# A change to a kernel

A Trainium2 kernel in Tile. Each change is traced through the code before it is run; then its result is given, and at the end why.

## The inputs

From the reference program:

~~~python
D_MODEL = 1024
BATCH = 1
SEQ = 1024
DEPTH = 1
N_HEADS_A = 4
HEAD_QK = 64
HEAD_V = 2 * HEAD_QK
ATTN_WIDTH = N_HEADS_A * HEAD_V
Q_BLOCK = 128
CONV_WIDTH = 512
CONV_KERNEL = 31
Q_COLS = N_HEADS_A * 2 * HEAD_QK
K_COLS = N_HEADS_A * 2 * HEAD_QK
V_COLS = ATTN_WIDTH
GLU_COLS = 2 * CONV_WIDTH
GATE_COLS = 2 * D_MODEL
IN_COLS = Q_COLS + K_COLS + V_COLS + GLU_COLS + GATE_COLS
D_FF = ((8 * D_MODEL + 3 * 256 - 1) // (3 * 256)) * 256
N_BUCKETS = 32
MAX_EXACT = 16
MAX_DISTANCE = 128
EPS = 1e-6
NEG_INF = -1e30
kernel_name = 'hybrid_diffattn_conformer_adaln_block'
_first_inputs = setup_inputs
_narrow_inputs = setup_inputs
~~~

The reference program's inputs, by name, type and shape:

~~~text
x: float32 [1, 1024, 1024]
c: float32 [1, 1024]
w_ada: float32 [1, 1024, 6144]
b_ada: float32 [1, 6144]
norm1_g: float32 [1, 1024]
norm2_g: float32 [1, 1024]
final_g: float32 [1024]
w_in: float32 [1, 1024, 4608]
lambda_q1: float32 [1, 64]
lambda_k1: float32 [1, 64]
lambda_q2: float32 [1, 64]
lambda_k2: float32 [1, 64]
rel_bias: float32 [32, 4]
attn_sub_g: float32 [1, 128]
w_o_attn: float32 [1, 512, 1024]
conv_w: float32 [1, 31, 512]
conv_b: float32 [1, 512]
conv_ln_g: float32 [1, 512]
conv_ln_b: float32 [1, 512]
w_o_conv: float32 [1, 512, 1024]
b_o_conv: float32 [1, 1024]
w_out: float32 [1, 1024, 1024]
w_ffn_in: float32 [1, 1024, 5632]
w_ffn_out: float32 [1, 2816, 1024]
~~~

## The kernel

This version passes the check below. Parts that the changes do not touch are left out, as marked.

~~~python
import math
from contextlib import ExitStack
from functools import partial
import concourse.bass as bass
import concourse.tile as tile
from concourse import mybir
from concourse.masks import make_identity
from concourse._compat import with_exitstack
F32 = mybir.dt.float32
F32R = mybir.dt.float32r
AF = mybir.ActivationFunctionType
ALU = mybir.AluOpType
AX = mybir.AxisListType
P = 128
S = 1024
D = 1024
KD = D // P
KH = KD // 2
# ... lines 19 to 23 left out
NFF = DFF // P
# ... lines 25 to 27 left out
HB = 512
# ... lines 29 to 63 left out
OCH = False
WA = (0, 0, 0, 0, 4, 4, 5, 5, 7)
AO = (0, 0, 1, 0, 0, 0, 2, 0)
AW = ((1, 0, 0, 1, 0, 7, 3, 0), (0, 0, 0, 0, 0, 0, 0, 0))
NWB = 10
# ... lines 69 to 72 left out
GP = 3
# ... lines 74 to 81 left out
O_CB = 72
O_LNG = 76
# ... lines 84 to 89 left out
def tile_hybrid_block(ctx: ExitStack, tc: tile.TileContext, xT, vecs, cvec, lamv, relb, bsel, bmask, jrev,
# ... lines 91 to 110 left out
    V, A, T, G = Engine(nc.vector), Engine(nc.scalar), Engine(nc.tensor), nc.gpsimd
# ... lines 112 to 115 left out
    wp = ctx.enter_context(tc.tile_pool(name="wp", bufs=2))
    tp = ctx.enter_context(tc.tile_pool(name="tp", bufs=4))
    sp = ctx.enter_context(tc.tile_pool(name="sp", bufs=NSLOT))
    dp = ctx.enter_context(tc.tile_pool(name="dp", bufs=1, space=bass.MemoryType.DRAM))
    def slot(name, dt=F32):
        return sp.tile([P, S], dt, tag="s4", name=name)
    def t2(name, dt=F32):
        return tp.tile([P, HB], dt, tag="t2", name=name)
# ... lines 124 to 128 left out
    def hf_sl(hf):
        return slice(hf * HB, (hf + 1) * HB)
    def split_hi(dst, src, scale=1.0):
        return A.activation(dst, src, AF.Copy, scale=scale)
    def split(hi, lo, src):
        split_hi(hi, src)
        V.tensor_tensor(out=lo, in0=src, in1=hi.bitcast(F32), op=ALU.subtract)
    def modulate(hi, lo, tmp, x, rstd, scale, shift):
        V.scalar_tensor_tensor(out=tmp, in0=x, scalar=scale, in1=rstd, op0=ALU.mult, op1=ALU.mult)
        A.activation(hi, tmp, AF.Identity, bias=shift)
        V.scalar_tensor_tensor(out=lo, in0=tmp, scalar=shift, in1=hi.bitcast(F32), op0=ALU.add, op1=ALU.subtract)
    class Weights:
        def __init__(self, src, n, name):
            self.src, self.n, self.name = src, n, name
        def load(self):
            self.raw = wp.tile([P, D], F32, tag="wraw", name=f"wr_{self.name}")
            if len(self.src.shape) == 3:
                k = self.src.shape[0]
                nc.sync.dma_start(self.raw[:, :self.n].rearrange("p (a n) -> p a n", a=k),
                                  self.src.rearrange("a p n -> p a n"))
            else:
                nc.sync.dma_start(self.raw[:, :self.n], self.src)
        def high(self):
            self.hi = wp.tile([P, D], F32R, tag="whi", name=f"wh_{self.name}")
            split_hi(self.hi[:, :self.n], self.raw[:, :self.n])
        def low(self):
            self.lo = wp.tile([P, D], F32R, tag="wlo", name=f"wl_{self.name}")
            V.tensor_tensor(out=self.lo[:, :self.n], in0=self.raw[:, :self.n], in1=self.hi.bitcast(F32)[:, :self.n],
                            op=ALU.subtract)
# ... lines 158 to 175 left out
    def sum_squares(st, m, src, n=KD, dve=False, one=False):
        sq = t2("sq")[:, 0:st.shape[-1]]
        if dve:
            last = V.tensor_tensor(out=sq, in0=src, in1=src, op=ALU.mult)
        else:
            last = A.activation(sq, src, AF.Square)
# ... lines 182 to 190 left out
    def rstd_from(pss, scale, after=None, new=None):
        if after is not None:
            table("natural_log", after)
        rs = []
        for ps in pss:
            r = (new or t2)("rstd")[:, 0:ps.shape[-1]]
            rs.append(r)
            lns = A.activation(r, ps, AF.Ln, bias=eps, scale=scale)
        with tc.issue_after(lns.ins):
            for r in rs:
                A.activation(r, r, AF.Exp, scale=-0.5)
        return rs
    def col(g, k):
        return cols[:, g * KD + k:g * KD + k + 1]
    def ada_sum(g, k, ch, run=lambda f, *a, **kw: f(*a, **kw)):
        i = g * KD + k
        run(V.tensor_tensor_reduce, out=ch, in0=ch, in1=crow, scale=1.0, scalar=bada[:, i:i + 1], op0=ALU.mult,
            op1=ALU.add, accum_out=col(g, k))
# ... lines 209 to 213 left out
    def ada_fetch(pool, tag, bufs=1):
# ... lines 215 to 218 left out
    def ada_step(pool, n=1, fixed=False):
        for _ in range(n):
            if ada_in:
                (g, k), ch, tag = ada_in.pop(0)
                if fixed:
                    with tc.issue_after(V.last.ins):
                        ada_sum(g, k, ch)
                else:
                    ada_sum(g, k, ch)
                if pool is not None:
                    ada_fetch(pool, *tag)
    def conv_steps(p, n):
        cv.append(u[p])
        cw = O_CW + p * CONV
        bias = vec[:, O_CB + p:O_CB + p + 1]
        def tap(s):
            return vec[:, cw + CONV - 1 - s:cw + CONV - s]
        for a in range(S - n, -1, -n):
            src = u[p]
# ... lines 238 to 270 left out
    bsum = small[:, 12:12 + KH]
# ... lines 272 to 279 left out
        V.tensor_scalar(out=bada[:, g * KD:(g + 1) * KD], in0=bada[:, g * KD:(g + 1) * KD], scalar1=1.0, scalar2=None,
                        op0=ALU.add)
# ... lines 282 to 293 left out
        return psG.tile([P, HB], F32, tag="G", name=name)
    with tc.tile_pool(name="psS", bufs=2, space=bass.MemoryType.PSUM) as psS, \
            tc.tile_pool(name="psT", bufs=2, space=bass.MemoryType.PSUM) as psT:
        def bankT(name):
            return psT.tile([P, HB], F32, tag="T", name=name)
        def rms_stat(get, dve=False):
# ... lines 300 to 336 left out
        with tc.tile_pool(name="st", bufs=2) as st:
# ... lines 338 to 362 left out
                    raw = wp.tile([P, D], F32, tag="wraw", name="wqk")
# ... lines 364 to 382 left out
            for j in range(2):
                pe(T.matmul, bcs[j], ones[0:1, :], crow[0:1, hf_sl(j)], start=True, stop=True)
# ... lines 385 to 388 left out
            for k in range(KD):
                sq = t2("sq")
                sqs.append(sq)
                act(A.activation, sq, xs[k], AF.Square)
                if k in KS:
                    j = KS.index(k)
                    act(A.activation, crow[:, hf_sl(j)], bcs[j], AF.Silu)
                if 0 < k < KD - 1:
                    vec_(V.tensor_tensor, out=sqs[0], in0=sqs[0], in1=sq, op=ALU.add)
# ... lines 398 to 404 left out
            act(A.activation, r0, ps, AF.Ln, bias=eps, scale=1.0 / D)
            act(A.activation, r0, r0, AF.Exp, scale=-0.5)
# ... lines 407 to 410 left out
            hs = hf_sl(0)
            def xn(k):
                if k < KD:
                    vec_(V.tensor_tensor, out=xs[k], in0=xs[k], in1=r0, op=ALU.mult)
            def lo0(k):
                vec_(V.tensor_tensor, out=hlo[k][:, hs], in0=xs[k], in1=hhi[k].bitcast(F32)[:, hs], op=ALU.subtract)
# ... lines 417 to 421 left out
            for k in range(KD):
                act(A.activation, xs[k], xs[k], AF.Identity, bias=col(0, k), scale=col(1, k))
# ... lines 424 to 426 left out
                if k % 2 == 0 and k + 2 < KD:
                    wvr.append(wv_load(k + 2))
# ... lines 429 to 445 left out
                vt = [(slice(t * P, (t + 1) * P), vps[t // 2][:, hf_sl(t % 2)]) for t in range(4)]
# ... lines 447 to 453 left out
                for i in range(QS[k - 1] if k else 0, QS[k]):
                    ks = slice(i * P, (i + 1) * P)
                    for j, w in enumerate(wqk):
                        mm3(gps[j], w[0][:, ks], w[1][:, ks], hhi[i][:, 0:HB], hlo[i][:, 0:HB], i == 0, i == KD - 1)
                for i in range(len(xs1), X1[k]):
                    xs1.append(xtile(i, 1))
            vf.extend(slot(f"vf{h}") for h in range(H))
            for t in range(4):
                evac_v(vps[t // 2][:, hf_sl(t % 2)], t)
# ... lines 463 to 468 left out
            for k in range(KD):
                ks = slice(k * P, (k + 1) * P)
                for j, w in enumerate(wqk):
                    mm3(gps[j], w[0][:, ks], w[1][:, ks], hhi[k][:, HB:S], hlo[k][:, HB:S], k == 0, k == KD - 1)
                for t in range(4, 8):
                    tcs = slice(t * P, (t + 1) * P)
                    mm3(vps[t // 2 - 2][:, hf_sl(t % 2)], hhi[k][:, tcs], hlo[k][:, tcs], wvh[k], wvl[k],
# ... lines 476 to 478 left out
            for t in range(4, 8):
                evac_v(vps[t // 2 - 2][:, hf_sl(t % 2)], t)
# ... lines 481 to 486 left out
        for j in range(2):
            V.tensor_tensor(out=lt[:, 2 * j, :], in0=lt[:, 2 * j, :], in1=lt[:, 2 * j + 1, :], op=ALU.mult)
            V.tensor_reduce(out=le[:, j:j + 1], in_=lt[:, 2 * j, :], axis=AX.X, op=ALU.add)
        A.activation(le, le, AF.Exp)
        V.tensor_tensor(out=nlam, in0=le[:, 0:1], in1=le[:, 1:2], op=ALU.subtract)
        V.tensor_scalar(out=nlam, in0=nlam, scalar1=LAM_INIT, scalar2=-1.0, op0=ALU.add, op1=ALU.mult)
        V.tensor_scalar(out=g08, in0=vec[:, O_SUBG:O_SUBG + 1], scalar1=(1.0 - LAM_INIT) * 2.0 ** -32, scalar2=None,
                        op0=ALU.mult)
# ... lines 495 to 502 left out
        V.tensor_tensor(out=bm[:H, 0:384], in0=bps[:H, 0:384], in1=bm[:H, 0:384], op=ALU.add)
# ... lines 504 to 516 left out
        class Proj:
            def __init__(self, col, begin, evac):
                self.begin, self.evac = begin, evac
                self.w = Weights(w_in[col], D, f"in{col}")
            def step(self, s):
# ... lines 522 to 527 left out
                mm3(self.ps, self.w.hi[:, ks], self.w.lo[:, ks], hhi[k][:, hf_sl(hf)], hlo[k][:, hf_sl(hf)],
# ... lines 529 to 531 left out
        def copy_half(ps, t, hf):
            A.activation(t[:, hf_sl(hf)], ps, AF.Copy)
# ... lines 534 to 545 left out
        def lin_proj(p):
            def begin():
                u.append(slot(f"u{p}"))
# ... lines 549 to 555 left out
        def ga_proj(m):
            def begin():
                y.append(slot(f"y{m}"))
# ... lines 559 to 565 left out
        def project(n):
            for _ in range(n):
# ... lines 568 to 570 left out
                if i + 1 < len(work):
                    nxt = work[i + 1].w
                    if s_ == WL[0]:
                        nxt.load()
                    if s_ == WL[1]:
                        nxt.high()
                    if s_ == WL[2]:
                        nxt.low()
                work[i].step(s_)
                pos[:] = (i, s_ + 1) if s_ < 2 * KD - 1 else (i + 1, 0)
        class Softmax:
            def __init__(self, h, i, qk):
                self.h, self.i, self.qk, self.n = h, i, qk, (i + 1) * P
                st = tp.tile([P, 16], F32, tag="mn", name="mn", bufs=4)
                self.mn, self.ls = st[:, 0:4], st[:, 4:6]
# ... lines 586 to 588 left out
            def scores(self, j, ps):
                q, kd, kl = self.qk[0][j], self.qk[1][j], self.qk[2][j]
                qs = slice(self.i * P, (self.i + 1) * P)
                for c0 in range(0, self.n, HB):
                    cs = slice(c0, min(self.n, c0 + HB))
                    T.matmul(ps[:, cs], q[:, qs], kd[:, cs], start=True, stop=False)
                    T.matmul(ps[:, cs], q[:, qs], kl[:, cs], start=False, stop=True)
            def softmax(self, j, ps, e):
                mn, n, w0 = self.mn, self.n, self.w0
                init = mn[:, 2 + j:3 + j] if self.i >= 2 else 3.0e38
                V.tensor_tensor_reduce(out=ps[:, w0:n], in0=ps[:, w0:n], in1=self.bw, scale=1.0, scalar=init,
                                       op0=ALU.add, op1=ALU.min, accum_out=mn[:, j:j + 1])
                A.activation(e[:, :n], ps[:, :n], AF.Exp, bias=mn[:, j:j + 1], scale=-1.0,
                             accum_out=self.ls[:, j:j + 1])
            def run(self, j):
                mn, w0 = self.mn, self.w0
                if self.n > HB:
# ... lines 606 to 610 left out
                    self.es.append(e)
                elif j == 0:
                    pt = psS.tile([P, S], F32, tag="S", name="sc")
                    et = wt.tile([P, S], F32, tag="e", name="e", bufs=4)
                    pss = [pt[:, hf_sl(j)] for j in range(2)]
                    self.es = [et[:, hf_sl(j)] for j in range(2)]
# ... lines 617 to 623 left out
        def weights(es, ls, n):
            V.reciprocal(ls, ls)
            if n >= E2A:
                V.tensor_tensor(out=ls[:, 1:2], in0=ls[:, 1:2], in1=nlam, op=ALU.mult)
                A.activation(es[1][:, :n], es[1][:, :n], AF.Copy, scale=ls[:, 1:2])
            else:
                V.tensor_scalar(out=es[1][:, :n], in0=es[1][:, :n], scalar1=ls[:, 1:2], scalar2=nlam, op0=ALU.mult,
                                op1=ALU.mult)
            V.scalar_tensor_tensor(out=es[0][:, :n], in0=es[0][:, :n], scalar=ls[:, 0:1], in1=es[1][:, :n],
                                   op0=ALU.mult, op1=ALU.add)
            return es[0]
        def turn(jp, t, ws):
            last = t == jp
            wps = bankT("wps")
            for kb in (2 * t, 2 * t + 1):
                for qi in range(2):
# ... lines 640 to 642 left out
                    if last and kb == 2 * jp + 1:
                        c0 = 2 * P
                    T.transpose(wps[:, c0:c0 + P], ws[qi][:, kb * P:(kb + 1) * P], ident)
            n = 3 * P if last else 4 * P
            th, tl = (wt.tile([P, n], F32R, tag=f"wt{n}", name=nm, bufs=2 if last else 6) for nm in ("wth", "wtl"))
# ... lines 648 to 662 left out
        class Norm:
            sc = 2.0 ** (10 - 7 - 64)
            def __init__(self, h, hf):
                self.af = aT[h][:, hf_sl(hf)]
            def square(self):
                self.sq = t2("asq")
                A.activation(self.sq, self.af, AF.Square, scale=2.0 ** -5)
            def rsqrt(self):
# ... lines 671 to 673 left out
                A.activation(self.r, self.ps, AF.Ln, bias=eps64, scale=self.sc)
                A.activation(self.r, self.r, AF.Exp, scale=-0.5)
                self.last = A.activation(self.sq, self.r, AF.Square)
            def newton(self):
                V.scalar_tensor_tensor(out=self.sq, in0=self.ps, scalar=heps, in1=self.sq, op0=ALU.add, op1=ALU.mult)
                A.activation(self.sq, self.sq, AF.Copy, bias=1.5, scale=-0.5 * self.sc)
            def scale(self):
                V.tensor_tensor(out=self.r, in0=self.r, in1=self.sq, op=ALU.mult)
                V.scalar_tensor_tensor(out=self.r, in0=self.ps, scalar=SQ_MAX, in1=self.r, op0=ALU.is_lt, op1=ALU.mult)
                V.scalar_tensor_tensor(out=self.af, in0=self.af, scalar=g08, in1=self.r, op0=ALU.mult, op1=ALU.mult)
        conv_pool.append(wt)
# ... lines 685 to 687 left out
        for h in range(H):
            aT.append(slot(f"a{h}"))
            vh = slot(f"vh{h}", F32R)
            vl = slot(f"vl{h}", F32R)
# ... lines 692 to 702 left out
            def C_(n):
                if n and convs:
                    ntaps[0] += n
                    with tc.issue_after(V.last.ins):
# ... lines 707 to 714 left out
            def T_(jp, *ts):
                for t in ts:
                    tw.setdefault(jp, []).append(turn(jp, t, (wf[2 * jp], wf[2 * jp + 1])))
            def V_(jp):
                av_pair(h, jp, tw[jp], vh, vl)
            def W_(hf):
                split(vh[:, hf_sl(hf)], vl[:, hf_sl(hf)], vf[h][:, hf_sl(hf)])
            def Y_(hf, stage):
                if stage == 0:
                    nm[hf] = Norm(h, hf)
                (nm[hf].square, nm[hf].rsqrt, nm[hf].newton, nm[hf].scale)[stage]()
            def G_(stage):
                if stage == 0:
                    assert pos[0] > 4 * h + 1
                    with tc.issue_after(nm[0].last.ins):
# ... lines 730 to 732 left out
                else:
# ... lines 734 to 736 left out
                    G_.last = V.tensor_tensor(out=u[h], in0=u[h], in1=gts[h], op=ALU.mult)
                    if h < NCA:
                        convs.append(conv_steps(h, HB))
            steps = dict(F=F_, C=C_, S=S_, N=N_, T=T_, V=V_, W=W_, Y=Y_, G=G_)
            for x in PLAN[h].split():
                steps[x[0]](*[int(a) for a in x[1:].split(",")])
            gated = G_.last
# ... lines 744 to 746 left out
    with tc.tile_pool(name="ps2", bufs=6, space=bass.MemoryType.PSUM) as ps2, ExitStack() as fxs:
# ... lines 748 to 751 left out
        def bank(name):
            return ps2.tile([P, HB], F32, tag="B", name=name)
        conv_pool[0] = sx
        convs.extend(conv_steps(p, S) for p in range(NCA, NCV))
        class ConvNorm:
            def means(self):
# ... lines 758 to 760 left out
                for p in range(1, NCV):
                    V.tensor_tensor(out=acc, in0=cv[0] if p == 1 else acc, in1=cv[p], op=ALU.add)
                self.acc = acc
            def center(self):
                for hf in range(2):
                    ps = bankG("mu")
                    T.matmul(ps, ones, self.acc[:, hf_sl(hf)], start=True, stop=True)
                    mu = t2("mu")
                    A.activation(mu, ps, AF.Copy, scale=1.0 / (NCV * P))
                    for p in range(NCV):
                        cf = cv[p][:, hf_sl(hf)]
                        V.tensor_tensor(out=cf, in0=cf, in1=mu, op=ALU.subtract)
            def squares(self):
                self.sqs = []
                for hf in range(2):
                    for p in range(NCV):
                        sq = t2("csq")
                        self.last = A.activation(sq, cv[p][:, hf_sl(hf)], AF.Square)
                        if p:
                            V.tensor_tensor(out=self.sqs[hf], in0=self.sqs[hf], in1=sq, op=ALU.add)
                        else:
                            self.sqs.append(sq)
            def scales(self):
# ... lines 784 to 786 left out
                self.rs = rstd_from(pvs, 1.0 / (NCV * P), self.last)
            def finish(self):
                for p in range(NCV):
                    for hf in range(2):
                        cf = cv[p][:, hf_sl(hf)]
                        V.tensor_tensor(out=cf, in0=cf, in1=self.rs[hf], op=ALU.mult)
                for p in range(NCV):
                    ch, cl = slot(f"cvh{p}", F32R), slot(f"cvl{p}", F32R)
                    cacts.append((ch, cl))
                    A.activation(cv[p], cv[p], AF.Silu, bias=vec[:, O_LNB + p:O_LNB + p + 1],
                                 scale=vec[:, O_LNG + p:O_LNG + p + 1])
# ... lines 798 to 804 left out
        def ga(m, w, low):
            y.append(xslot(f"y{m}"))
            for hf in range(2):
                ps = (bankG if m == NGA else bank)("ga")
                gemm_half(ps, w, hacts, hf)
                A.activation(y[m][:, hf_sl(hf)], ps, AF.Sigmoid)
                advance(convs, CG[hf])
                if hf == 0:
                    low()
                    if m == NGA:
                        split_a(range(AS, H))
        def oa(m0, w, low):
            for i, m in enumerate((m0, m0 + 1)):
                for hf in range(2):
                    ps = bank("oa")
                    gemm_half(ps, [t[:, i * HB:(i + 1) * HB] for t in w], aacts, hf)
                    V.tensor_tensor(out=y[m][:, hf_sl(hf)], in0=ps, in1=y[m][:, hf_sl(hf)], op=ALU.mult)
                    advance(convs, CO[i])
                    if i == 0 and hf == 1:
                        low()
        def gc(m, w, low):
            sgcs.append(slot(f"sgc{m}"))
            for hf in range(2):
                f = stages.get((m, hf))
                if f == cn.finish:
                    low()
                    low = lambda: None
# ... lines 832 to 835 left out
                A.activation(sgcs[m][:, hf_sl(hf)], ps, AF.Sigmoid)
                advance(convs, CG[hf])
                if hf == 0:
                    low()
                ada_step(sx, AG[2 * m + hf], True)
        jobs = [(ga, m, Weights(w_in[GA + m], D, f"ga{m}")) for m in range(NGA, KD)]
        for m in range(0, KD, 2):
            i = [j[1] for j in jobs].index(m + 1) + 1
            jobs.insert(i + OAD if m + 2 < KD else len(jobs), (oa, m, Weights(w_oa[m:m + 2], D, f"oa{m}")))
        jobs.extend((gc, m, Weights(w_in[GA + KD + m], D, f"gc{m}")) for m in range(KD))
# ... lines 846 to 848 left out
        jobs[1][2].load()
        jobs[1][2].high()
        aacts = []
        def split_a(hs):
            for h in hs:
                aacts.append((slot(f"ah{h}", F32R), slot(f"al{h}", F32R)))
                split(*aacts[h], aT[h])
        split_a(range(AS))
        def run(jobs):
            for i, (job, m, w) in enumerate(jobs):
                nxt = jobs[i + 1] if i + 1 < len(jobs) else None
                if nxt and i:
                    nxt[2].load()
                    nxt[2].high()
                low = nxt[2].low if nxt else lambda: None
                if job == oc and m == 0:
                    in_order(OCH, (T, V))
                job(m, (w.hi, w.lo), low)
        yacts = []
        x1 = []
        h2acts = []
        def oc(m0, w, low):
            for i, m in enumerate((m0, m0 + 1)):
                yh = slot(f"yh{m}", F32R)
                yl = slot(f"yl{m}", F32R)
                yacts.append((yh, yl))
                for hf in range(2):
                    hs = hf_sl(hf)
                    sg = sgcs[m][:, hs]
                    ps = bank("oc")
                    gemm_half(ps, [t[:, i * HB:(i + 1) * HB] for t in w], cacts, hf)
                    V.scalar_tensor_tensor(out=sg, in0=ps, scalar=vec[:, O_BOC + m:O_BOC + m + 1],
                                           in1=sg, op0=ALU.add, op1=ALU.mult)
                    V.tensor_tensor(out=sg, in0=y[m][:, hs], in1=sg, op=ALU.add)
                    split(yh[:, hs], yl[:, hs], sg)
                    if i == 0 and hf == 1:
                        low()
                ada_step(sx, AO[m], OCH)
        class Norm2:
            def __init__(self, hf):
                self.hs = hf_sl(hf)
                self.one = hf == 0
            def add(self, m):
                self.sq = t2("sq")
                last = A.activation(self.sq, x1[m][:, self.hs], AF.Square)
                if m == 0:
                    self.acc = self.sq
                elif m < KD - 1 or self.one:
                    V.tensor_tensor(out=self.acc, in0=self.acc, in1=self.sq, op=ALU.add)
                if m == KD - 3:
                    self.last = last
            def stat(self):
                st = bankG("st2")
# ... lines 902 to 908 stand in the diff
            def shift(self, m):
                x = x1[m][:, self.hs]
                A.activation(x, x, AF.Identity, bias=col(3, m))
            def apply(self, m):
                self.scale(m)
                self.shift(m)
        norms = [Norm2(hf) for hf in range(2)]
        x1_d = dp.tile([KD, P, S], F32, name="x1_d")
        g_d = dp.tile([NFF, P, S], F32, name="g_d")
        gs_d = dp.tile([NST * 7, P, S], F32R, name="gs_d")
        acts = {}
        fx, ada_last = [], []
        def fslot(name, dt=F32):
            return fx[0].tile([P, S], dt, tag="raw", name=name, bufs=2)
        def act_block(name, j, src):
            t = slot(f"{name}_{j}", F32R)
            acts.setdefault(name, []).append(t)
            split(t[:, :HB], t[:, HB:], src)
        def apply0(m):
            norms[0].apply(m)
            act_block("A11" if m < KH else "A12", m % KH, x1[m][:, :HB])
        def wo(i, w, low):
            hf, m = divmod(i, KD)
            hs = hf_sl(hf)
            if i == 0:
                ada_step(None, len(ada_in), OCH)
                sxs.close()
                fx.append(fxs.enter_context(tc.tile_pool(name="fx", bufs=1)))
                for _ in range(2):
                    ada_fetch(fx[0], "raw", 2)
            if hf == 0:
# ... lines 940 to 945 stand in the diff
                norms[0].stat()
            V.scalar_tensor_tensor(out=x1[m][:, hs], in0=ps, scalar=col(2, m), in1=x1[m][:, hs],
# ... lines 948 to 957 stand in the diff
                for n in range(LEAD):
                    prepare(n)
        class Pair:
            PRODUCTS = (("A11", "B11", "X"), ("S1", "T1", "Z"), ("S2", "T2", "X"), ("S4", "B22", "Z"),
                        ("S3", "T3", "X"), ("A12", "B21", "Y"), ("A22", "T4", "X"))
            n = HB
            def __init__(self, i):
                self.i = i
                self.up = i % 2 == 1
                self.f = i // 2 * 2
                self.w, self.banks, self.kept = {}, {}, {}
            def shape(self, ap):
                return ap
            def raw(self, odd):
                if odd:
                    return fx[0].tile([P, D], F32, tag="raw", name="rawu", bufs=2)
                return wp.tile([P, D], F32, tag="wraw", name="rawg")
            def load(self):
                raw = []
                for n in range(2):
                    raw.append(self.raw(self.up))
                    nc.sync.dma_start(raw[n], w_fi[self.f + n + (NFF if self.up else 0)])
                (b11, b21), (b12, b22) = ((t[:, :HB], t[:, HB:]) for t in raw)
                self.b = dict(B11=b11, B21=b21, B12=b12, B22=b22)
            def source(self, name):
                b, n = self.b, self.n
                if name == "T1":
                    self.t = fx[0].tile([P, S], F32, tag="tt", name="tt", bufs=2)
                if name[0] == "T":
                    b[name] = self.shape(self.t[:, n:2 * n] if name == "T3" else self.t[:, :n])
                    x, y = dict(T1=("B12", "B11"), T2=("B22", "T1"), T3=("B22", "B12"), T4=("B21", "T2"))[name]
                    V.tensor_tensor(out=b[name], in0=b[x], in1=b[y], op=ALU.subtract)
                return b[name]
            def prepare(self, p):
                self.low(self.high(p))
            def high(self, p):
                name = self.PRODUCTS[p][1]
                src = self.b[name] if name in self.b else self.source(name)
# ... lines 996 to 1004 stand in the diff
                return acts[name]
            def product(self, p, part=None):
                an, bn, x = self.PRODUCTS[p]
                part = part or range(self.n // P)
                if part[0] == 0:
                    self.first = x not in self.banks
                first = self.first
                if first and part[0] == 0:
                    self.banks[x] = bank("f" + x.lower())
                w = self.w[bn]
                for k in part:
                    a = self.blocks(an)[k]
                    ks = slice(k * P, (k + 1) * P)
                    ls = slice(self.n + k * P, self.n + (k + 1) * P)
                    mm3(self.banks[x], w[:, ks], w[:, ls], a[:, :HB], a[:, HB:], first and k == 0,
                        k == self.n // P - 1, skip_group_check=not first)
            def keep(self, name, x):
                self.kept[name] = t2("kept" + name)
                A.activation(self.kept[name], self.banks[x], AF.Copy)
            def out(self, hf, n, x, kept=None):
                sg = hidden[self.f + n] = hidden.get(self.f + n) or slot(f"g{self.f + n}")
                sg, ps = sg[:, hf_sl(hf)], self.banks[x]
                if not self.up:
                    if kept:
                        V.tensor_tensor(out=sg, in0=ps, in1=self.kept[kept], op=ALU.add)
                    A.activation(sg, sg if kept else ps, AF.Silu)
                    return
                if kept:
                    t = self.kept[kept]
                    V.tensor_tensor(out=t, in0=ps, in1=t, op=ALU.add)
                    ps = t
                V.tensor_tensor(out=sg, in0=ps, in1=sg, op=ALU.mult)
            def evacuate(self, p):
                if p == 0:
                    self.keep("a", "X")
                elif p == 1:
                    self.keep("c", "Z")
                elif p == 2:
                    self.keep("b", "X")
                elif p == 3:
                    self.out(0, 1, "Z", "b")
                elif p == 4:
                    self.out(1, 1, "X", "c")
                    self.store(1)
                elif p == 5:
                    self.out(0, 0, "Y", "a")
                else:
                    self.out(1, 0, "X")
                    self.store(0)
            def store(self, n):
                f = self.f + n
                if self.up and f // 2 not in STR and f < NFF - 2:
                    G.dma_start(g_d[f], hidden[f])
        class Group(Pair):
            n = GP * P
# ... lines 1060 to 1065 left out
            def load(self):
                b = []
                for n in range(2):
                    raw = self.raw(self.up)
                    c0 = 2 * P * STR[0] + self.g * 2 * self.n
                    nc.sync.dma_start(raw[:, :2 * self.n], w_fo[self.m + n][:, c0:c0 + 2 * self.n])
                    t = raw[:, :2 * self.n].rearrange("p (a h n) -> p h a n", h=2, n=P)
                    b.append((t[:, 0], t[:, 1]))
                (b11, b21), (b12, b22) = b
                self.b = dict(B11=b11, B21=b21, B12=b12, B22=b22)
            def blocks(self, name):
                return gacts[self.g][name]
            def evacuate(self, p):
                hf, n, x = self.OUT[p]
                t = x1[self.m + n][:, hf_sl(hf)]
                V.scalar_tensor_tensor(out=t, in0=self.banks[x], scalar=col(5, self.m + n), in1=t, op0=ALU.mult,
                                       op1=ALU.add)
        def g_steps(i):
            a11, a21 = (hidden[2 * i][:, hf_sl(hf)] for hf in range(2))
            a12, a22 = (hidden[2 * i + 1][:, hf_sl(hf)] for hf in range(2))
            def step(name, src, x=None, y=None, op=ALU.subtract):
                def f():
                    t = src
                    if x is not None:
                        t = src if src is not None else t2("gs1")
                        V.tensor_tensor(out=t, in0=x, in1=y, op=op)
                    if name in ("A11", "S1", "S4"):
                        b = slot("gst", F32R)
                    else:
                        b = fx[0].tile([P, D], F32R, tag="wb", name="gstw", bufs=NWB - 4)
                    split_hi(b[:, :HB], t)
                    def rest():
                        V.tensor_tensor(out=b[:, HB:], in0=t, in1=b[:, :HB].bitcast(F32), op=ALU.subtract)
                        G.dma_start(gs_d[(i - STR[0]) * 7 + GB.index(name)], b)
                    return rest
                return f
            return [step("A12", a12), step("A22", a22), step("A11", a11), step("S1", None, a21, a22, ALU.add),
                    step("S3", a21, a11, a21), step("S2", a11, a22, a21), step("S4", a12, a12, a11)]
        hidden = {}
        pairs = [Pair(i) for i in range(NFF)]
        order = [(pairs[j], p) for p in (0, 5, 1, 2, 3, 4, 6) for j in range(2)]
        order += [(g, p) for g in pairs[2:] for p in range(7)]
        nblock, nfx = [0], [NWB - 4]
        def weight_block():
            n = nblock[0] % (nfx[0] + 4)
            nblock[0] += 1
            if n < nfx[0]:
                return fx[0].tile([P, D], F32R, tag="wb", name="wb", bufs=NWB - 4)
            return wp.tile([P, D], F32R, tag="whi" if n % 2 else "wlo", name="wbp")
# ... lines 1115 to 1124 stand in the diff
                    if 0 <= i - k < KH:
# ... lines 1126 to 1144 stand in the diff
            split_hi(t[:, :HB], src)
# ... lines 1146 to 1163 stand in the diff
        in_order(True, (T, V, A))
        for m in range(WA[KD], KD):
            apply0(m)
        two = pairs[:2]
        V.tensor_tensor(out=bsum, in0=cols[:, 3 * KD:3 * KD + KH], in1=cols[:, 3 * KD + KH:4 * KD], op=ALU.add)
        def products(p):
            for k in range(KH):
                for g in two:
                    g.product(p, (k,))
        def evacuations(p):
# ... lines 1174 to 1210 stand in the diff
        evacuations(6)
        prepare(16)
        nprep = 17
        gacts = {}
        x1 = []
        ORDER = [a for a, b, x in Pair.PRODUCTS]
        wanted = [(g, name, k) for g in range(NST // GP) for name in ORDER for k in range(GP)]
        def fetch_blocks(group, n):
            while n and wanted and wanted[0][0] == group:
                n -= 1
                g, name, k = wanted.pop(0)
                if GP * ORDER.index(name) + k in ((2, 3), (3, 4), (5, 6))[g]:
                    t = fx[0].tile([P, D], F32R, tag="wb", name="gbw", bufs=NWB - 4)
                else:
                    t = slot("gb", F32R)
                nc.gpsimd.dma_start(t, gs_d[(g * GP + k) * 7 + GB.index(name)])
                gacts.setdefault(g, {}).setdefault(name, []).append(t)
        def x1r():
            x1.append(slot(f"x1r{len(x1)}"))
            with tc.issue_after(T.last.ins):
                nc.sync.dma_start(x1[-1], x1_d[len(x1) - 1])
        seq = pairs + [Group(i) for i in range(NST // GP * KD // 2)]
        order += [(g, p) for g in seq[NFF:] for p in range(7)]
        late = []
        for n, (g, p) in enumerate(order):
            if n < 14:
                continue
            i = n // 7
            first = i < NFF
            if p == (1 if first else 3) and i + 2 < len(seq):
                seq[i + 2].load()
            g.product(p)
            if first and g.up and p == 4 and g.i // 2 in STR:
                late = g_steps(g.i // 2)
            lows = []
            for _ in range(2):
                if nprep < len(order) and nprep <= n + (LEAD if n < 16 else LEAD - 1 if nprep < 7 * NFF else LEAD2):
                    nfx[0] = NWB - 6 if nprep < 7 * NFF else 2
                    h = order[nprep][0]
                    lows.append(partial(h.low, h.high(order[nprep][1])))
                    nprep += 1
            if late:
                lows.append(late.pop(0)())
            g.evacuate(p)
            for f in lows:
                f()
            if first:
                if not g.up and p == 5 and ada_todo and g.i >= 4:
                    (c, k), ch = ada_todo.pop(0), slot("ada2")
                    nc.sync.dma_start(ch, w_ada[c, k])
                    ada_last.append((c, k, ch))
                if g.up and p == 2 and ada_last:
                    ada_sum(*ada_last.pop(0))
# ... lines 1264 to 1272 stand in the diff
                if i == NFF + 1 and p < 2:
                    with tc.issue_after(T.last.ins):
                        G.dma_start(g_d[NFF - 2 + p], hidden[NFF - 2 + p])
                if g.m == 2 and p == 0:
                    fetch_blocks(g.g + 1, 7)
                elif g.m == KD - 2:
                    fetch_blocks(g.g + 1, GP)
        in_order(False, (T, V, A))
        def fetch(f):
            raw = slot(f"gl{f}", F32R)
            nc.sync.dma_start(raw.bitcast(F32), g_d[f])
            return raw
        def g_split(f, raw):
            hi = slot(f"gh{f}", F32R)
            split(hi, raw, raw.bitcast(F32))
            return hi, raw
        grp = [f for f in range(NFF) if f // 2 not in STR]
        n = len(grp)
        raws = [fetch(f) for f in grp]
        g_acts = [g_split(f, raw) for f, raw in zip(grp, raws)]
        wl = []
        for q in range(0, KD, S // (n * P)):
            nm = S // (n * P)
            lo = slot("fol", F32R)
            hi = slot("foh", F32R)
            raw = wp.tile([P, D], F32, tag="wraw", name="for")
# ... lines 1299 to 1302 left out
            for i in range(nm):
                wl.append((hi[:, i * n * P:(i + 1) * n * P], lo[:, i * n * P:(i + 1) * n * P]))
        parts = (slice(0, HB), slice(HB, HB + HB // 2), slice(HB + HB // 2, S))
# ... lines 1306 to 1310 left out
        def end(hs, engine):
            sums = rest if hs == parts[-1] else [accs[hs]]
            for i, t in enumerate(sums):
                T.matmul(stf[hs], ones, t, start=(i == 0 and not rest), stop=(i == len(sums) - 1))
            r = rstd_from([stf[hs]], 1.0 / D, lasts[hs], fslot if hs != parts[-1] else None)[0]
            for m in range(KD):
                t = x1[m][:, hs]
                if weighted(hs, m):
                    engine.tensor_tensor(out=t, in0=t, in1=r, op=ALU.mult)
                else:
                    V.scalar_tensor_tensor(out=t, in0=t, scalar=fg(m), in1=r, op0=ALU.mult, op1=ALU.mult)
                (nc.scalar if m % 2 and hs == parts[-1] else nc.sync).dma_start(outT[m][:, hs], t)
        for i, hs in enumerate(parts):
            nt = hs.stop - hs.start
            stf[hs] = bankG("stf")[:, 0:nt]
            one = hs != parts[-1]
            for m in range(KD):
                ps = bank("fo")[:, 0:nt]
                for k, (ah, al) in enumerate(g_acts):
                    ks = slice(k * P, (k + 1) * P)
                    mm3(ps, wl[m][0][:, ks], wl[m][1][:, ks], ah[:, hs], al[:, hs], k == 0, k == n - 1)
                    if not one and m == KD - 1 and k == 1:
                        T.matmul(stf[hs], ones, accs[hs], start=True, stop=False)
                if i and m == EP:
                    end(parts[i - 1], G)
                t = x1[m][:, hs]
                V.scalar_tensor_tensor(out=t, in0=ps, scalar=col(5, m), in1=t, op0=ALU.mult, op1=ALU.add)
                final = KD - 1 if one else KD - NL - 1
                sq = t2("sq")[:, 0:nt] if m else bank("acc")[:, 0:nt]
                if one or m < KD - 1:
                    sqi = A.activation(sq, t, AF.Square)
                else:
                    V.tensor_tensor(out=sq, in0=t, in1=t, op=ALU.mult)
                if m == 0:
                    accs[hs] = sq
                elif one or m < KD - NL:
                    acc = sq if m == final else accs[hs]
                    V.tensor_tensor(out=acc, in0=accs[hs], in1=sq, op=ALU.add)
                    accs[hs] = acc
                else:
                    rest.append(sq)
                if m == (KD - 3 if one else KD - 2):
                    lasts[hs] = sqi
                if weighted(hs, m):
                    A.activation(t, t, AF.Copy, scale=fg(m))
# ... lines 1356 to 1371 left out
def kernel(x, c, w_ada, b_ada, norm1_g, norm2_g, final_g, w_in, lambda_q1, lambda_k1, lambda_q2, lambda_k2,
# ... lines 1373 to 1393 left out
    wada = np.ascontiguousarray(np.transpose(w_ada[0])).reshape(6, KD, P, D)
    wv = np.ascontiguousarray(w_in[0][:, 1024:1536]).reshape(KD, P, HB)
# ... lines 1396 to 1404 left out
    for n, a in named:
        arrays[f"in_{n}"] = a
        args.append(nc.dram_tensor(f"in_{n}", a.shape, mybir.dt.from_np(a.dtype), kind="ExternalInput").ap())
# ... lines 1408 to 1412 left out
    return np.ascontiguousarray(np.transpose(oT.reshape(D, S))).reshape(1, S, D)
~~~

## The check

Each version is built for the chip and then run in the instruction-level simulator with its race detector on. The run must end, and the outputs must be finite and agree with the reference within bounds. A version can fail by a data race, a semaphore race, a deadlock, NaN or inf, wrong values, a read of memory that it has not written, or a refusal by the build. The simulator fills memory that was never written with NaN and refuses most reads of bytes that still belong to an earlier tile. Tile gives a tile its slot at its first write; tiles of one tag take their slots in the order in which the code first writes them, while other ready work may be reordered; a deadlock over slots is found when the kernel is built.

## Change 1, to the kernel above

~~~diff
--- before.py
+++ after.py
@@ -902,7 +902,7 @@
                 T.matmul(st, ones, self.acc, start=True, stop=self.one)
                 if not self.one:
                     T.matmul(st, ones, self.sq, start=False, stop=True)
-                self.r = rstd_from([st], 1.0 / D, self.last)[0]
+                self.r = rstd_from([st], 1.0 / D, self.last, None if self.one else slot)[0]
             def scale(self, m):
                 x = x1[m][:, self.hs]
                 V.scalar_tensor_tensor(out=x, in0=x, scalar=col(4, m), in1=self.r, op0=ALU.mult, op1=ALU.mult)
@@ -940,6 +940,8 @@
                 x1.append(slot(f"x1_{m}"))
                 nc.sync.dma_start(x1[m], xT[m])
             low()
+            if i:
+                ada_step(fx[0], AW[(i - 1) // KD][(i - 1) % KD], OCH)
             ps = bank("wo")
             gemm_half(ps, w, yacts, hf)
             if i == KD + WS:
@@ -948,10 +950,12 @@
                                    op0=ALU.mult, op1=ALU.add)
             G.dma_start(x1_d[m][:, hs], x1[m][:, hs])
             norms[hf].add(m)
-            ada_step(fx[0], AW[hf][m], OCH)
             if hf:
                 for j in range(WA[m], WA[m + 1]):
                     apply0(j)
+            if i == 2 * KD - 1:
+                for j in range(KH - 2):
+                    weigh22(j)
             if i == 2 * KD - 2:
                 pairs[0].load()
                 pairs[1].load()
@@ -996,9 +1000,13 @@
                 w = self.w[name] = weight_block()
                 split_hi(self.shape(w[:, :self.n]), src)
                 return w, src
-            def low(self, part):
+            def low(self, part, dma=False):
                 w, src = part
                 n = self.n
+                if dma:
+                    A.activation(w[:, n:2 * n], w[:, :n].bitcast(F32), AF.Copy, scale=-1.0)
+                    G.dma_start(w[:, n:2 * n], src, accum_op=ALU.add)
+                    return
                 V.tensor_tensor(out=self.shape(w[:, n:2 * n]), in0=src, in1=self.shape(w[:, :n].bitcast(F32)),
                                 op=ALU.subtract)
             def blocks(self, name):
@@ -1115,10 +1123,10 @@
         def prepare(n):
             if n < len(order):
                 order[n][0].prepare(order[n][1])
-        def both(*ns):
+        def both(*ns, dma=False):
             parts = [(order[n][0], order[n][0].high(order[n][1])) for n in ns]
             for g, part in parts:
-                g.low(part)
+                g.low(part, dma)
         def staged(*stages):
             for i in range(KH + len(stages) - 1):
                 for k, f in enumerate(stages):
@@ -1126,19 +1134,46 @@
                         f(i - k)
         def new_block(name):
             acts[name] = [None] * KH
-        sums1 = {}
+        wide, sums1, a22s = [], [], []
+        def weigh22(j):
+            a22s.append(x1[KH + j][:, HB:])
+            A.activation(a22s[j], a22s[j], AF.Copy, scale=col(4, KH + j))
+        def weigh1(j):
+            if j % 2 == 0:
+                wide.append(slot(f"s1_{j}"))
+            sums1.append(wide[-1][:, hf_sl(j % 2)])
+            V.scalar_tensor_tensor(out=sums1[j], in0=x1[j][:, HB:], scalar=col(4, j), in1=a22s[j], op0=ALU.mult,
+                                   op1=ALU.add)
         def scale1(j):
-            for m in (j, KH + j):
-                norms[1].scale(m)
+            if j >= KH - 2:
+                weigh1(j)
+            t = sums1[j]
+            V.tensor_tensor(out=t, in0=t, in1=norms[1].r, op=ALU.mult)
             acts["S1"][j] = slot(f"S1_{j}", F32R)
-            t = sums1[j] = two[j % 2].t[:, HB:]
-            V.tensor_tensor(out=t, in0=x1[j][:, HB:], in1=x1[KH + j][:, HB:], op=ALU.add)
             A.activation(acts["S1"][j][:, :HB], t, AF.Identity, bias=bsum[:, j:j + 1])
-            for m in (j, KH + j):
-                norms[1].shift(m)
         def low1(j):
             t = acts["S1"][j]
             V.scalar_tensor_tensor(out=t[:, HB:], in0=sums1[j], scalar=bsum[:, j:j + 1],
+                                   in1=t[:, :HB].bitcast(F32), op0=ALU.add, op1=ALU.subtract)
+        def sum2(j):
+            t = sums1[j]
+            V.scalar_tensor_tensor(out=t, in0=t, scalar=bsum[:, j:j + 1], in1=x1[j][:, :HB], op0=ALU.add,
+                                   op1=ALU.subtract)
+            high("S2", j, t)
+        def sum3(j):
+            norms[1].scale(j)
+            a21 = x1[j][:, HB:]
+            V.scalar_tensor_tensor(out=a21, in0=x1[j][:, :HB], scalar=col(3, j), in1=a21, op0=ALU.subtract,
+                                   op1=ALU.subtract)
+            high("S3", j, a21)
+        def sum22(j):
+            t = a22s[j]
+            V.tensor_tensor(out=t, in0=t, in1=norms[1].r, op=ALU.mult)
+            acts["A22"][j] = slot(f"A22_{j}", F32R)
+            A.activation(acts["A22"][j][:, :HB], t, AF.Identity, bias=col(3, KH + j))
+        def low22(j):
+            t = acts["A22"][j]
+            V.scalar_tensor_tensor(out=t[:, HB:], in0=a22s[j], scalar=col(3, KH + j),
                                    in1=t[:, :HB].bitcast(F32), op0=ALU.add, op1=ALU.subtract)
         def high(name, j, src):
             t = acts[name][j] = slot(f"{name}_{j}", F32R)
@@ -1146,18 +1181,10 @@
         def low(name, j, src):
             t = acts[name][j]
             V.tensor_tensor(out=t[:, HB:], in0=src, in1=t[:, :HB].bitcast(F32), op=ALU.subtract)
-        def sums(j):
-            a11, a21, a22 = x1[j][:, :HB], x1[j][:, HB:], x1[KH + j][:, HB:]
-            V.tensor_tensor(out=a21, in0=a11, in1=a21, op=ALU.subtract)
-            V.tensor_tensor(out=a11, in0=a22, in1=a21, op=ALU.subtract)
-            high("S2", j, a11)
         def sum4(j):
             a12 = x1[KH + j][:, :HB]
-            V.tensor_tensor(out=a12, in0=a12, in1=x1[j][:, :HB], op=ALU.subtract)
+            V.tensor_tensor(out=a12, in0=a12, in1=sums1[j], op=ALU.subtract)
             high("S4", j, a12)
-        def blocks(name, get):
-            new_block(name)
-            staged(lambda j: high(name, j, get(j)), lambda j: low(name, j, get(j)))
         jobs += [(oc, m, Weights(w_oc[m:m + 2], D, f"oc{m}")) for m in range(0, KD, 2)]
         jobs.extend((wo, i, Weights(w_out[i % KD], D, f"wo{i}")) for i in range(2 * KD))
         run(jobs)
@@ -1174,37 +1201,44 @@
             for g in two:
                 g.evacuate(p)
         both(6, 7, 8, 9)
+        for j in range(KH - 2):
+            weigh1(j)
+        for t in ("T3", "T4"):
+            for g in two:
+                g.source(t)
+        pairs[2].load()
+        pairs[3].load()
         two[0].product(0)
         norms[1].stat()
+        for j in range(KH - 2, KH):
+            weigh22(j)
         two[1].product(0)
-        evacuations(0)
         new_block("S1")
         for g in two:
             g.product(5)
         staged(scale1, low1)
+        both(10, 11, dma=True)
+        evacuations(0)
         products(1)
         new_block("S2")
-        staged(sums, lambda j: low("S2", j, x1[j][:, :HB]))
+        staged(sum2, lambda j: low("S2", j, sums1[j]))
         evacuations(5)
         evacuations(1)
         products(2)
         new_block("S4")
         staged(sum4, lambda j: low("S4", j, x1[KH + j][:, :HB]))
+        both(12, 13, dma=True)
         evacuations(2)
         products(3)
-        for t in ("T3", "T4"):
-            for g in two:
-                g.source(t)
-        pairs[2].load()
-        pairs[3].load()
-        both(10, 11)
-        blocks("S3", lambda j: x1[j][:, HB:])
+        new_block("S3")
+        staged(sum3, lambda j: low("S3", j, x1[j][:, HB:]))
         evacuations(3)
         for g in two:
             g.product(4)
-        both(12, 13)
-        blocks("A22", lambda j: x1[KH + j][:, HB:])
-        evacuations(4)
+        two[0].evacuate(4)
+        new_block("A22")
+        staged(sum22, low22)
+        two[1].evacuate(4)
         for g in two:
             g.product(6)
         both(14, 15)
@@ -1264,9 +1298,10 @@
                 if i == NFF - 2 and p == 5:
                     fetch_blocks(0, 4)
                 if i == NFF - 1:
-                    fetch_blocks(0, GP)
-                    if p >= 5:
+                    if p == 0:
                         x1r()
+                        x1r()
+                    fetch_blocks(0, GP if p else 1)
             else:
                 if p in (3, 5) and len(x1) < KD:
                     x1r()
~~~

### Trace

1. Hunks in order.
 - `Norm2.stat`: for `norms[1]`, `r` moves from tag `t2` to an `s4` slot.
 - `wo`: `ada_step` moves from the end of trip i to the start of trip i+1; `weigh22(0)` and `weigh22(1)` are added at i = 15.
 - `low`: a DMA accumulate variant. `both`: a `dma` argument.
 - S1, S2, S3, S4, A22 are recomputed through `weigh*`, `scale1`, `sum2`, `sum3`, `sum22`; two wide `s4` tiles appear.
 - The top-level sequence is reordered: T3, T4 and the loads of pairs 2 and 3 come earlier, `evacuations(0)` later.
 - Tail: two `x1r()` at p = 0 of the last pair.

2. `ada_step` move. Old counts in the first half were 1,0,0,1,0,7,3,0 after i = 0..7. New: `AW[(i - 1) // KD][(i - 1) % KD]` gives the same counts at i = 1..8. The skipped one, after i = 15, is `AW[1][7] = 0`. Are the columns ready for `apply0`? `WA` starts it at m = 3 of the second half, i = 11, later than i = 8. `fx[0]` exists from i = 0, and the `raw` tiles are loaded by `pairs[1]` only at i = 14. This closes.

3. `weigh22(0)` and `weigh22(1)` at i = 15. They scale `x1[4]` and `x1[5]`, upper half, in place. Those halves were finished at i = 12 and 13, squared by `add`, and sent by `G.dma_start(x1_d[m][:, hs], ...)`, all earlier in the code, so Tile orders the overwrite after those reads. `a22s` is bound before `run(jobs)`. `weigh22(2)` and `weigh22(3)` touch `x1[6]` and `x1[7]` after `norms[1].stat()`; their squares are taken too. `apply0` touches only the lower halves.

4. Algebra by hand for j = 0. `sums1[0] = x1[0]*c4 + a22s[0]`, times `r`, plus `bsum` is A21 + A22 = S1. `sum2` gives S1 − A11 = S2, leaving A11 in place. `sum4` gives A12 − S2. `sum3` gives (A11 − c3) − x·c4·r = A11 − A21. `sum22` gives a22·c4·r, with c3 added in `high` and in `low22`. Index order: `weigh1(0)`, `weigh1(1)`, then 2 and 3 inside `scale1`, each after its `weigh22`; j = 2 opens the second wide tile, j = 3 takes its upper half. The values agree with the removed code up to rounding.

5. Order of reuse of `sums1`: S1's `low1(j)` runs over all j before `sum2` rewrites it; S2's low runs before `sum4` reads. `staged(sum2, low S2)` reads `sums1[j]` after the write. This closes.

6. T tiles. T4 overwrites T2 in `t[:, :n]`. Is T2 still needed? `both(6, 7, 8, 9)` covers order 6 and 7 (T2) and 8 and 9 (B22), high and low, before the `source` loop. T3 goes to `t[:, n:2n]`, which no longer serves as `sums1` scratch. T4 reads B21, T3 reads B22 and B12; then the raws are dead and `pairs[2].load()`, `pairs[3].load()` may take their buffers, `wraw` and `raw` with two each.

7. Weight ring of 10: blocks 0 to 5 in `wb`, 6 to 9 in `whi`/`wlo`. Blocks 10 and 11 reuse 0 and 1 (product 0), placed after both `product(0)` and `product(5)`. Blocks 12 and 13 reuse 2 and 3 (product 5). Blocks 14 and 15 reuse 4 and 5 (product 1). Each reuse follows its last reader in the code, so the in-order T, V and A streams do not wait on something behind themselves.

8. DMA accumulate: `A.activation(w[:, n:2 * n], w[:, :n].bitcast(F32), AF.Copy, scale=-1.0)`, then `G.dma_start(..., src, accum_op=ALU.add)`. The first writes −hi, so the bytes exist before the accumulate reads them; the result is src − hi. Is the form legal? The Trainium skill's DMA page ties accumulate and cast to the GpSimd queue, and a float32r destination counts as a cast; `G` is that queue. The page also warns that nothing holds the bytes during the accumulate; the destination is touched otherwise only by the ACT write before and the matmul after, both ordered by Tile's dependencies. The source tile `t` is reallocated for pair 2's T1 only after that DMA. Whether accumulate and cast may be combined is not stated by the skill; no printed line refuses it.

9. PSUM tag `B`, 6 banks: X, X at product 0, Y, Y at 5, Z, Z at 1. `evacuations(0)` copies X before `products(2)` accumulates into it; the later position still precedes that. `t2` of 4: kept a (2), then c and b, with a freed by `evacuations(5)`. `r` leaving `t2` relieves this tag: held until A22, it would have occupied one of the four.

10. `s4` pressure, with `NSLOT` left out. At `A22_0`: A11, A12, S1, S2, S4, S3 are 24; `x1[4..7]` 4; hidden 2; `r` 1; the new block 1: 32 in all. The wide tiles are gone after `sum4(3)`. The old code needed 31 at the same point. At S4: x1 8, A blocks 8, `r` 1, wides 2, S1 and S2 8, hidden 1 make 28; with the wides released in turn the peak stays near 30. So a pool of exactly 31 would deadlock; 32 slots suffice. The printed pools `wp` (24 KiB), `t2` (8 KiB) and `fx` (40 KiB) beside 128 KiB total 200 KiB of about 208, so 32 is possible. The constant is unseen.

11. Tail: two `x1r` at p = 0 follow the last reads of A11's four tiles; with `gb` S1 k = 1 that makes three claims. Fetch count 4 + 1 + 6·3 = 23 covers the 21 blocks.

12. The riskiest points are the accumulate DMA, closed by the queue it uses and the −hi write in front, and the one extra `s4` tile held by `r`, left open by the unseen `NSLOT`. No wrong operand, stale read or value error follows from the printed lines, so the forecast is a pass, with a slot deadlock as the main alternative.

Verdict before the run: it passes the check (chance of passing: 71 in 100).

### Result

The version passed the check. It also gave the right result on a Trainium2 chip.

## Why change 1 passed

A near version deadlocked:

~~~text
DeadlockException: Deadlock detected!
Tile rawg_5951 (needed by I-5952, InstDMACopy from kernel.py::983) is waiting for a slot of tag 'wraw' of pool 'wp' (bufs=2); all of that tag's slots are held by rawg_5593, rawg_5595.
Tile rawu_6086 (needed by I-6087, InstDMACopy from kernel.py::983) is waiting for a slot of tag 'raw' of pool 'fx' (bufs=2); all of that tag's slots are held by rawu_5597, rawu_5599.
Tile keptb_5794 (needed by I-5795, InstActivation from kernel.py::101) is waiting for a slot of tag 't2' of pool 'tp' (bufs=4); all of that tag's slots are held by keptb_5792, keptc_5740, keptc_5742, rstd_5618.
[cut]
~~~

From that version to this one:

~~~diff
--- before.py
+++ after.py
@@ -903,5 +903,5 @@
                 if not self.one:
                     T.matmul(st, ones, self.sq, start=False, stop=True)
-                self.r = rstd_from([st], 1.0 / D, self.last)[0]
+                self.r = rstd_from([st], 1.0 / D, self.last, None if self.one else slot)[0]
             def scale(self, m):
                 x = x1[m][:, self.hs]
~~~

The weak point is how long `norms[1].r` lives. Before the change all its reads were in `scale1`, ahead of `evacuations(1)`. Now `sum3` reads it through `norms[1].scale(j)`, and `sum22` with `in1=norms[1].r`, both after `evacuations(2)`.

Tag `t2` has four slots. `evacuations(5)` is the last read of the two `kept a` tiles. `evacuations(1)` then takes two slots for `kept c`, held until the two `evacuate(4)` calls, and `evacuations(2)` needs two for `kept b`, held until `evacuations(3)`. With `r` in `t2` that makes five.

The near version differs only in that argument. Its message lists the four holders, `keptb_5792, keptc_5740, keptc_5742, rstd_5618`, while `keptb_5794` waits. Each holder's last read stands later in the code, likely behind that blocked copy in the in-order streams. The `wraw` and `raw` waits are likely downstream.

`None if self.one else slot` moves `r` to an `s4` slot, leaving four tiles for four slots. The deciding rule comes from the message and the pool code: a tile gets a slot only when one of its tag is free. The simulator run and the chip run both passed.

The trace in hindsight. Step 9 decided it: it found `r` held until A22 in `t2`, but only as "it would have occupied one of the four". It did not add up two `kept c`, two `kept b` and `r` to five, so it did not say that the hunk prevents a deadlock. One detail of step 4 is false: `sum22` does not call `high`; its own `A.activation` adds c3 as `bias`, and the algebra still holds. Step 10 rested on the left-out `NSLOT`; its 32 at `A22_0` recounts as 24 + 4 + 2 + 1 + 1, and the pass shows there was room. Step 8 left open whether accumulate and cast combine in one DMA; the chip run gave the right result with it.

To carry over. When a change moves the last read of a pooled tile later, count that tag's live tiles at each later first write against `bufs`, including tiles whose readers come after that write.
